# A change to a kernel

A Trainium2 kernel in Tile. Each change is traced through the code before it is run; then its result is given, and at the end why.

## The inputs

From the reference program:

~~~python
D_MODEL = 1024
BATCH = 1
SEQ = 512
DEPTH = 2
GRID_W = 64
CTX_LEN = 256
N_EVEN = (DEPTH + 1) // 2
N_ODD = DEPTH // 2
HEAD_DIM_A = 64
E_A = D_MODEL
HEADS_A = E_A // HEAD_DIM_A
E_B = D_MODEL
LORA_W = 64
LORA_A = 64
SHORT_CONV = 3
E_C = 2 * D_MODEL
CONF_CONV = 31
PROJ_EVEN = 4 * E_A + 4 * E_B
EVEN_SPLITS = [E_A, 2 * E_A, 3 * E_A, 4 * E_A, 4 * E_A + E_B, 4 * E_A + 2 * E_B, 4 * E_A + 3 * E_B]
RMS_EPS = 1e-6
LN_EPS = 1e-5
GN_EPS = 64e-5
kernel_name = "hybrid_rwkv7_shortconv_conformer_dit"
_drawn_inputs = setup_inputs
def setup_inputs(seed: int = 0) -> dict:
    key = jax.random.key(seed)
    ks = iter(jax.random.split(key, 40))
    nrm = lambda shape, s: jax.random.normal(next(ks), shape, jnp.float32) * s
    uni = lambda shape, lo, hi: jax.random.uniform(next(ks), shape, jnp.float32, lo, hi)
    D = D_MODEL
    return {
        "x": nrm((BATCH, SEQ, D), 1.0),
        "c": nrm((BATCH, D), 1.0),
        "ctx": nrm((BATCH, CTX_LEN, D), 1.0),
        "c_ctx": nrm((D,), 1.0),
        "mod_w": nrm((DEPTH, D, 3 * D), 0.5 * D ** -0.5),
        "mod_b": nrm((DEPTH, 3 * D), 0.01),
        "g_pre": 1.0 + nrm((DEPTH, D), 0.02),
        "g_post": 1.0 + nrm((DEPTH, D), 0.02),
        "ev_w_in": nrm((N_EVEN, D, PROJ_EVEN), D ** -0.5),
        "ev_w_out": nrm((N_EVEN, E_A + E_B, D), (E_A + E_B) ** -0.5),
        "ev_mu_rkv": uni((N_EVEN, 3, E_A), 0.0, 1.0),
        "ev_mu_wa": uni((N_EVEN, 2, D), 0.0, 1.0),
        "ev_w0": uni((N_EVEN, 2, E_A), -6.0, -0.5),
        "ev_w1": nrm((N_EVEN, 2, D, LORA_W), D ** -0.5),
        "ev_w2": nrm((N_EVEN, 2, LORA_W, E_A), 0.5 * LORA_W ** -0.5),
        "ev_a0": nrm((N_EVEN, 2, E_A), 0.1),
        "ev_a1": nrm((N_EVEN, 2, D, LORA_A), D ** -0.5),
        "ev_a2": nrm((N_EVEN, 2, LORA_A, E_A), 0.5 * LORA_A ** -0.5),
        "ev_k_k": 0.85 + nrm((N_EVEN, E_A), 0.05),
        "ev_k_a": 1.0 + nrm((N_EVEN, E_A), 0.05),
        "ev_r_k": nrm((N_EVEN, 2, HEADS_A, HEAD_DIM_A), 0.1),
        "ev_lnx_w": 1.0 + nrm((N_EVEN, E_A), 0.02),
        "ev_lnx_b": nrm((N_EVEN, E_A), 0.01),
        "ev_sc_w": nrm((N_EVEN, SHORT_CONV, E_B), SHORT_CONV ** -0.5),
        "od_w_in": nrm((N_ODD, D, 3 * E_C), D ** -0.5),
        "od_dw_w": nrm((N_ODD, CONF_CONV, E_C), CONF_CONV ** -0.5),
        "od_dw_b": nrm((N_ODD, E_C), 0.01),
        "od_ln_w": 1.0 + nrm((N_ODD, E_C), 0.02),
        "od_ln_b": nrm((N_ODD, E_C), 0.01),
        "od_w_out": nrm((N_ODD, E_C, D), E_C ** -0.5),
    }
def setup_inputs(seed=0):
    import zlib
    import numpy as np
    out = dict(_drawn_inputs(seed))
    spreads = {}
    factors = {'mod_b': 3.266,
     'g_pre': 3.867,
     'g_post': 6.965,
     'ev_mu_wa': 3.896,
     'ev_w1': 6.425,
     'ev_w2': 6.448,
     'ev_a0': 7.632,
     'ev_k_k': 22.088,
     'ev_k_a': 2.817,
     'ev_lnx_w': 200.0,
     'ev_lnx_b': 200.0,
     'od_dw_b': 8.0,
     'od_ln_w': 133.541,
     'od_ln_b': 200.0,
     'ctx': 3.237,
     'c_ctx': 7.036}
    for name, (base, spread) in spreads.items():
        noise = np.random.default_rng([zlib.crc32(name.encode()), seed]).standard_normal(out[name].shape)
        drawn = base * np.exp(spread * noise) if base else spread * noise
        out[name] = __import__('jax').numpy.asarray(drawn.astype(out[name].dtype))
    for name, factor in factors.items():
        out[name] = (out[name] * factor).astype(out[name].dtype)
    return out
~~~

## The kernel

This version passes the check below. Parts that the changes do not touch are left out, as marked.

~~~python
import math
TS = False
from contextlib import ExitStack, nullcontext
import concourse.bass as bass
import concourse.tile as tile
from concourse import mybir
from concourse._compat import with_exitstack
F32 = mybir.dt.float32
F32R = mybir.dt.float32r
AF = mybir.ActivationFunctionType
ALU = mybir.AluOpType
PSUM = bass.MemoryType.PSUM
DRAM = bass.MemoryType.DRAM
P = 128
D = 1024
KT = 8
SEQ = 512
CTX = 256
TOK = CTX + SEQ
NPAIR = 8
CH = 64
NCTX = CTX // CH
NLAT = SEQ // CH
NCH = NCTX + NLAT
EC = 2048
NDFT = 79
NPROD = 119
KAPPA = math.exp(-0.5)
RMS_EPS = 1e-6
LN_EPS = 1e-5
GN_EPS = 64e-5
COLS_A = [("g_pre0", 8), ("mod_b0", 24), ("c", 8), ("c_ctx", 8), ("mu_wa", 16),
          ("mu_rkv", 24), ("w0", 16), ("a0", 16), ("k_k", 8)]
COLS_B = [("k_a", 8), ("r_k", 16), ("lnx_w", 8), ("lnx_b", 8), ("sc_w", 24),
          ("mod_b1", 24), ("g_pre1", 8), ("g_post", 16)]
COLS_C = [("ln_w", 16), ("ln_b", 16)]
@with_exitstack
def kernel_body(ctx: ExitStack, tc: tile.TileContext, I: dict, out: bass.AP):
    nc = tc.nc
    V, S, G, T = nc.vector, nc.scalar, nc.gpsimd, nc.tensor
    def mm(o, lhsT, rhs, start, stop):
        return T.matmul(o, lhsT, rhs, start=start, stop=stop)
    def mm3(o, ah, al, bh, bl, start, stop):
        T.matmul(o, ah, bh, start=start, stop=False)
        T.matmul(o, ah, bl, start=False, stop=False)
        T.matmul(o, al, bh, start=False, stop=stop)
    cp = ctx.enter_context(tc.tile_pool(name="cp", bufs=1))
    dp = ctx.enter_context(tc.tile_pool(name="dp", bufs=1, space=DRAM))
    def const(name, shape, dt=F32):
        return cp.tile(shape, dt, tag=name, name=name)
# ... lines 51 to 54 left out
    G.memset(epsr[:, 2:3], GN_EPS)
    nc.sync.dma_start(ident, I["ident"])
    colsrc = {
        "g_pre0": I["g_pre"][0], "mod_b0": I["mod_b"][0], "c": I["c"][0], "c_ctx": I["c_ctx"],
# ... lines 59 to 65 left out
    colt = []
    for gi, grp in enumerate((COLS_A, COLS_B, COLS_C)):
        colt.append(const(f"cols{gi}", [P, sum(n for _, n in grp)]))
        off = 0
        for nm, n in grp:
            colpos[nm] = (gi, off, n)
            off += n
    def col(nm, j, n=1):
        gi, off, _ = colpos[nm]
        return colt[gi][:, off + j : off + j + n]
    s2 = const("s2", [P, KT, 2])
    modc0 = const("modc0", [P, 16, 2])
    gsc0 = const("gsc0", [P, 8, 2])
    gate0 = const("gate0", [P, 8])
    modc1 = const("modc1", [P, 24])
    gsc1 = const("gsc1", [P, 8])
    hcol = const("hcol", [P, 80])
    ysp = dp.tile([16, P, SEQ], F32, tag="ysp", name="ysp")
    psp = dp.tile([NPAIR, 4, P, SEQ], F32, tag="psp", name="psp")
    x1d = dp.tile([4, P, D], F32, tag="x1d", name="x1d")
    gvd = dp.tile([2, D], F32, tag="gvd", name="gvd")
    ps = ctx.enter_context(tc.tile_pool(name="ps", bufs=1, space=PSUM))
    w_in = I["ev_w_in"][0]
    wo = I["ev_w_out"][0]
    ORDER = list(range(8, 16)) + list(range(8))
    env = {}
    def bank(name, tag):
        return ps.tile([P, 512], F32, tag=tag, name=name, bufs=2 if tag in ("at", "zo") else 1)
    def hilo(src, raw, hi, lo, eng=nc.sync):
        dst = raw if len(src.shape) == 2 else raw.rearrange("p (k c) -> p k c", c=src.shape[2])
        eng.dma_start(dst, src)
        S.copy(hi, raw)
        V.tensor_tensor(out=lo, in0=raw, in1=hi, op=ALU.subtract)
        return hi, lo
    def out_step(acc, k, n, yh, yl, wh, wl):
        for m in range(2):
            ms = slice(m * P, (m + 1) * P)
            mm3(acc[m][n], yh[:, ms], yl[:, ms], wh, wl, k == ORDER[0], k == ORDER[-1])
    with ExitStack() as l0:
        flip = {"mm": 0, "at": 0, "seq": ("at", "at")}
        def ps_mm(name):
            flip["mm"] ^= 1
            return ps.tile([P, 512], F32, tag=f"mm{flip['mm']}", name=name)
        def ps_at(name):
            tag = flip["seq"][flip["at"] % len(flip["seq"])]
            flip["at"] += 1
            return ps.tile([P, 512], F32, tag=tag, name=name, bufs=2 if tag == "at" else 1)
        def start(st, hlat, hch, hcl):
            sp = st.enter_context(tc.tile_pool(name="sp", bufs=1, reuse_waits="tile"))
            for gi, grp in enumerate((COLS_A, COLS_B, COLS_C)):
                rw = sp.tile([P, P], F32, tag=f"rows{gi}", name=f"rows{gi}")
# ... lines 117 to 134 left out
            w1c = sp.tile([P, KT, 2, 64], F32, tag="w1c", name="w1c")
            a1c = sp.tile([P, KT, 2, 64], F32, tag="a1c", name="a1c")
# ... lines 137 to 139 left out
            tokt = sp.tile([P, 6, D], F32, tag="tokt", name="tokt")
            for j in range(2):
                nc.sync.dma_start(tokt[:, j, :], I["ctx"][0, j * P : (j + 1) * P, :])
            for j in range(4):
                nc.sync.dma_start(tokt[:, 2 + j, :], I["x"][0, j * P : (j + 1) * P, :])
            mp = [ps.tile([P, 512], F32, tag=t, name=f"mp{q}", bufs=2) for q, t in enumerate(("zo", "zo", "at", "at"))]
            for kt in range(KT):
                mw = sp.tile([P, 2 * D], F32, tag="mw", name=f"mw{kt}", bufs=3)
# ... lines 148 to 150 left out
            ss = sp.tile([P, 6], F32, tag="ss", name="ss")
            hp = sp.tile([P, KT, 772], F32, tag="hp", name="hp")
# ... lines 153 to 155 left out
            rs = sp.tile([P, 6], F32, tag="rs", name="rs")
            S.activation(rs, ss, AF.Sqrt, bias=epsr[:, 0:1], scale=1.0 / D)
            V.reciprocal(rs, rs)
            for j in range(6):
                V.tensor_scalar(out=tokt[:, j, :], in0=tokt[:, j, :], scalar1=rs[:, j : j + 1], scalar2=None,
                                op0=ALU.mult)
            for c0, cn in ((0, 1), (257, 2), (771, 1)):
                G.memset(hp[:, :, c0 : c0 + cn], 0.0)
            for kt in range(KT):
                for (j0, nj, o0) in ((0, 2, 1), (2, 4, 259)):
                    pt = ps_mm(f"xt{kt}_{j0}")
                    for j in range(nj):
                        T.transpose(pt[:, j * P : (j + 1) * P], tokt[:, j0 + j, kt * P : (kt + 1) * P], ident)
                    S.copy(hp[:, kt, o0 : o0 + nj * P], pt[:, : nj * P])
            mrow = sp.tile([P, 2 * D], F32, tag="mw", name="mrow", bufs=3)[0:2]
# ... lines 171 to 180 left out
            for kt in range(KT):
                for (z, n, d0) in ((1, CTX, 1), (0, SEQ, 259)):
                    hv = hp[:, kt, d0 : d0 + n]
                    V.tensor_scalar(out=hv, in0=hv, scalar1=gsc0[:, kt, z : z + 1], scalar2=modc0[:, kt, z : z + 1],
# ... lines 185 to 189 left out
        def lora(sp, hp, w1c, a1c, lorc):
            pwl, pal = (ps.tile([P, 512], F32, tag="zo", name=n, bufs=2) for n in ("pwl", "pal"))
            pwc = ps_at("pwc")
            for kt in range(KT):
                h1 = hp[:, kt, 1:771]
                dh = sp.tile([P, 770], F32, tag="dh", name=f"dh{kt}", bufs=2)
                G.tensor_tensor(out=dh, in0=hp[:, kt, 0:770], in1=hp[:, kt, 2:772], op=ALU.add)
                V.scalar_tensor_tensor(out=dh, in0=dh, scalar=0.5, in1=h1, op0=ALU.mult, op1=ALU.subtract)
                xwa = sp.tile([P, 2 * D], F32, tag="mw", name=f"xw{kt}", bufs=3)
                for (zi, w, pl) in ((0, w1c, pwl), (1, a1c, pal)):
                    xw = xwa[:, zi * D : zi * D + 770]
                    V.scalar_tensor_tensor(out=xw, in0=dh, scalar=col("mu_wa", zi * 8 + kt), in1=h1,
                                           op0=ALU.mult, op1=ALU.add)
                    lhs = w[:, kt].rearrange("p a b -> p (a b)")
                    mm(pl, lhs, xw[:, 258:770], kt == 0, kt == KT - 1)
                    mm(pwc[:, zi * CTX : (zi + 1) * CTX], lhs, xw[:, 0:CTX], kt == 0 and zi == 0, kt == KT - 1 and zi == 1)
            S.activation(lorc[0], pwc[:, 0:CTX], AF.Tanh)
            S.activation(lorl[0], pwl, AF.Tanh)
            S.copy(lorc[1], pwc[:, CTX : 2 * CTX])
            S.copy(lorl[1], pal)
        cvp = l0.enter_context(tc.tile_pool(name="cvp", bufs=1, reuse_waits="tile"))
        H0 = cvp.tile([P, NPAIR, 2, P], F32, tag="H0", name="H0")
        ones = cvp.tile([P, 1], F32, tag="ones", name="ones")
        G.memset(ones, 1.0)
        omu = cvp.tile([P, 24], F32, tag="omu", name="omu")
        hmu = cvp.tile([P, 24], F32, tag="hmu", name="hmu")
        hka = cvp.tile([P, 8], F32, tag="hka", name="hka")
        oka = cvp.tile([P, 8], F32, tag="oka", name="oka")
        blk = cvp.tile([P, P], F32, tag="blk", name="blk")
        ctr = cvp.tile([P, P], F32, tag="ctr", name="ctr")
        maskE = cvp.tile([P, 2, P], F32, tag="maskE", name="maskE")
        scm = cvp.tile([P, NLAT * 66], F32, tag="scm", name="scm")
        unit = cvp.tile([P, 32, 16], F32, tag="unit", name="unit")
        lorl = [cvp.tile([P, SEQ], F32, tag=t, name=t) for t in ("tanhl", "xal")]
        uhs = [ps.tile([P, 512], F32, tag=f"uh{i}", name=f"uh{i}") for i in range(2)]
        for u in uhs:
            V.memset(u, 0.0)
        half = {}
        def hc(nmh, j):
            return hcol[:, half[nmh] + j : half[nmh] + j + 1]
        def w_half(src, name):
            return hilo(src, *(env["wp"].tile([P, 512], dt, tag=t, name=t + name, bufs=3)
                               for t, dt in (("wr", F32), ("wh", F32R), ("wl", F32R))))
        def load_w(cb, name):
            src = w_in[:, cb * P : (cb + 1) * P].rearrange("(k p) c -> p k c", p=P)
            return [w_half(src[:, 4 * b : 4 * b + 4, :], f"{name}{b}") for b in range(2)]
        def proj(w, o, h, n):
            for kt in range(KT):
                ks = slice(kt % 4 * P, kt % 4 * P + P)
                wh, wl = w[kt // 4]
                mm3(o, wh[:, ks], wl[:, ks], h[0][:, kt, :], h[1][:, kt, :], kt == 0, kt == KT - 1)
        def ch3(t):
            return t.rearrange("p (c x) -> p c x", x=CH)
        def tl(tag, name, n, bufs=1):
            return env["wk"].tile([P, env["n"]], F32, tag=tag, name=name, bufs=bufs)[:, :n]
        def shifted(pl, res, p, which):
            j, n = which * 8 + p, pl.shape[1]
            S.activation(res, pl, AF.Copy, scale=omu[:, j : j + 1])
            V.scalar_tensor_tensor(out=res[:, 1:n], in0=pl[:, 0 : n - 1], scalar=hmu[:, j : j + 1],
                                   in1=res[:, 1:n], op0=ALU.mult, op1=ALU.add)
            V.scalar_tensor_tensor(out=res[:, 0 : n - 1], in0=pl[:, 1:n], scalar=hmu[:, j : j + 1],
                                   in1=res[:, 0 : n - 1], op0=ALU.mult, op1=ALU.add)
        def project(p, which, ctx_too):
            nm = "rkv"[which] + str(p)
            w = load_w(which * 8 + p, nm)
            rc = None
            if ctx_too:
                pc = ps_mm("pc" + nm)[:, :CTX]
                proj(w, pc, env["hc"], CTX)
                rc = prj.tile([P, CTX], F32, tag="c" + nm[0], name="c" + nm, bufs=2)
                shifted(pc, rc, p, which)
            pl = ps_mm("pl" + nm)
            proj(w, pl, env["hl"], SEQ)
            rl = prj.tile([P, SEQ], F32, tag="spl", name="l" + nm, bufs=2)
            shifted(pl, rl, p, which)
            nc.sync.dma_start(psp[p, which], rl)
            return rc
        def state(p, lat, q0):
            n, nch = (SEQ, NLAT) if lat else (CTX, NCTX)
            return {"lat": lat, "nm": ("l" if lat else "c") + str(p), "p": p, "n": n, "nch": nch, "q0": q0}
        def prep_ctx(p, q0):
            st = state(p, False, q0)
            st["k"] = project(p, 1, True)
            st["v"] = project(p, 2, True)
            st["r"] = None
            return st
        def prep_lat(p):
            st = state(p, True, 0)
            for which in (1, 2, 0):
                t = env["wk"].tile([P, SEQ], F32, tag="rkv"[which] + "_", name="rkv"[which] + st["nm"], bufs=env["nr"])
                nc.sync.dma_start(t, psp[p, which])
                st["rkv"[which]] = t
            return st
        def prep_b(st):
            wk = env["wk"]
            p, lat, n, nch, nm, q0 = (st[x] for x in ("p", "lat", "n", "nch", "nm", "q0"))
            k_, v_, r_ = st["k"], st["v"], st["r"]
            wdt = P if lat else CH
            nq = 2 * nch
            lw = wk.tile([P, 2, P], F32, tag="lw", name="lw" + nm, bufs=2)
# ... lines 290 to 293 left out
            S.activation(sq, k_, AF.Square, scale=col("k_k", p))
            pl = ps_at("ss" + nm)[:, :n]
            mm(pl, blk, sq, True, True)
            ct = tl("tmp", "rnc" + nm, n, 3)
            V.transpose(ct, pl)
            nb = n // 32
            rq = wk.tile([P, nb], F32, tag="rnq", name="rnq" + nm, bufs=2)
            S.activation(rq, ct.rearrange("p (a b) -> p a b", b=32)[:, :, 0], AF.Sqrt)
            V.tensor_scalar(out=rq, in0=rq, scalar1=1e-12, scalar2=None, op0=ALU.max)
            V.reciprocal(rq, rq)
            rk = tl("tmp", "rr" + nm, n, 3)
# ... lines 305 to 307 left out
            UV = wk.tile([P, nch, P], F32, tag="UV", name="UV" + nm, bufs=env["nb"])
            for g in range(nch // 4):
                pv = ps_at(f"pv{nm}{g}")
                for c in range(4):
                    mm(pv[64:128, c * P : (c + 1) * P], v_[:, (4 * g + c) * CH : (4 * g + c + 1) * CH], ctr, True, True)
                S.copy(UV[64:128, 4 * g : 4 * g + 4, :], pv[64:128].rearrange("p (c x) -> p c x", x=P))
            E = wk.tile([P, 2, nq, wdt], F32, tag="E", name="E" + nm, bufs=env["nb"])
# ... lines 315 to 318 left out
            for z in range(2):
                rows = slice(64 * z, 64 * z + 64)
                tanhT, xaT = lorl if lat else env["lorc"]
                sg = env["sg"]
                pl = ps_at(f"lw{nm}{z}")[:, :n]
                mm(pl, lw[rows, 0, :], tanhT[rows, :], True, True)
                S.activation(sg[:, :, 1:65], ch3(pl), AF.Tanh, bias=hc("w0", z * 8 + p), scale=0.5)
                V.tensor_scalar(out=sg[:, :, 1:65], in0=sg[:, :, 1:65], scalar1=1.0, scalar2=None, op0=ALU.add)
                pl = ps_at(f"la{nm}{z}")[:, :n]
                mm(pl, lw[rows, 1, :], xaT[rows, :], True, True)
                a = tl("a", f"a{nm}{z}", n, 1)
                S.activation(a, pl, AF.Tanh, bias=hc("a0", z * 8 + p), scale=0.5)
                cum = wk.tile([P, nch, 66], F32, tag="P", name=f"P{nm}{z}")
                cumf = cum.rearrange("p c x -> p (c x)")
# ... lines 333 to 337 left out
                PC = wk.tile([P, nch], F32, tag=f"PC{z}", name=f"PC{nm}{z}", bufs=2 * env["nb"])
                S.copy(PC, cum[:, :, 64])
                st["PC"].append(PC)
                kd = tl("kd", f"kd{nm}{z}", n)
                V.tensor_scalar(out=kd, in0=a, scalar1=hka[:, p : p + 1], scalar2=oka[:, p : p + 1],
                                op0=ALU.mult, op1=ALU.add)
                V.tensor_tensor(out=kd, in0=kd, in1=k_, op=ALU.mult)
                if lat and z == 0:
                    V.tensor_scalar(out=bon, in0=kd, scalar1=col("r_k", p), scalar2=None, op0=ALU.mult)
                elif lat:
                    V.scalar_tensor_tensor(out=bon, in0=kd, scalar=col("r_k", 8 + p), in1=bon,
# ... lines 349 to 351 left out
                AR = wk.tile([P, nch, wdt], F32, tag="AR", name=f"AR{nm}{z}", bufs=2 * env["nb"])
                BK = wk.tile([P, nch, P], F32, tag="BK", name=f"BK{nm}{z}")
# ... lines 354 to 363 left out
                V.tensor_tensor(out=BK[:, :, CH:], in0=kdc, in1=iPr[:, :, ::-1] if z else iPr, op=ALU.mult)
                st["AR"].append(AR)
                BKt = wk.tile([P, nch, P], F32, tag="BKt", name=f"BKt{nm}{z}", bufs=2 * env["nb"])
                st["BKt"].append(BKt)
                for g in range(nch // 4):
                    u0 = z * nch + 4 * g
                    for h in range(2):
# ... lines 371 to 373 left out
                        for c in range(4):
                            cc = 4 * g + c
                            mm(pav[:, c, :], BK[hs, cc, :], AR[hs, cc, 0:wdt], True, True)
                        V.tensor_tensor(out=E[:, h, u0 : u0 + 4, :], in0=pav,
                                        in1=maskE[:, z : z + 1, 0:wdt].to_broadcast([P, 4, wdt]), op=ALU.mult)
# ... lines 379 to 388 left out
            if lat:
                pb = ps_at("pbon" + nm)
                mm(pb, blk, bon, True, True)
                V.scalar_tensor_tensor(out=bon, in0=pb, scalar=0.5, in1=v_, op0=ALU.mult, op1=ALU.mult)
                st["bv"] = bon
        def solve(sts):
            wk, Nt = env["wk"], env["Nt"]
            eng = V
            nm = sts[0]["nm"]
            X = wk.tile([P, 32, 32], F32, tag="X", name="X" + nm)
            Y = wk.tile([P, 32, 16], F32, tag="Y", name="Y" + nm)
            tmp = wk.tile([P, 256], F32, tag="xtmp", name="xtmp" + nm)
            S.copy(Y, unit)
            V.transpose(X.rearrange("p (r s) t -> p t r s", r=2),
                        Nt.rearrange("p q t -> p t q").unsqueeze(2).to_broadcast([P, 32, 2, 16]))
            for i in range(31, 0, -1):
                c0 = i // 2
                m = 16 - c0
                tv = tmp[:, : i * m].rearrange("p (a b) -> p a b", b=m)
                eng.tensor_tensor(out=tv, in0=X[:, :i, i : i + 1].to_broadcast([P, i, m]),
                                  in1=Y[:, i : i + 1, c0:].to_broadcast([P, i, m]), op=ALU.mult)
                eng.tensor_tensor(out=Y[:, :i, c0:], in0=Y[:, :i, c0:], in1=tv, op=ALU.add)
            R1 = Nt
            R2 = wk.tile([P, 16, 32], F32, tag="R2", name="R2" + nm)
            V.transpose(R1.rearrange("p q (c r) -> p c r q", r=2), Y.rearrange("p (a b) c -> p c a b", a=2))
            V.transpose(R2, R1)
            for st in sts:
                E, nch, q0, nmp = st["E"], st["nch"], st["q0"], st["nm"]
                nq = 2 * nch
                N12 = wk.tile([P, nq, 32], F32, tag="N12", name="N12" + nmp)
                Gs = N12
                S.copy(N12[64:96], E[0:32, 1, :, 32:64])
                for h in range(2):
                    for b in range(2):
                        src = R1[64 * h + 32 * b : 64 * h + 32 * b + 32, q0 : q0 + nq, :]
                        bs = slice(32 * b, 32 * b + 32)
                        V.tensor_copy(E[bs, h, :, bs], src)
                pg = ps.tile([P, 512], F32, tag="zo", name="pg" + nmp, bufs=2)
                px = ps.tile([P, 512], F32, tag="zo", name="px" + nmp, bufs=2)
                for h in range(2):
                    r1, r2 = slice(64 * h, 64 * h + 32), slice(64 * h + 32, 64 * h + 64)
                    for q in range(nq):
                        lh = N12[64:96, q, :] if h else E[0:32, 0, q, 32:64]
                        mm(pg[r2, q * 32 : q * 32 + 32], lh, R2[r1, q0 + q, :], True, True)
                    S.copy(Gs[r2], pg[r2, : nq * 32].rearrange("p (c x) -> p c x", x=32))
                for h in range(2):
                    r1, r2 = slice(64 * h, 64 * h + 32), slice(64 * h + 32, 64 * h + 64)
                    for q in range(nq):
                        mm(px[r1, q * 32 : q * 32 + 32], Gs[r2, q, :], R1[r2, q0 + q, :], True, True)
                    S.copy(E[0:32, h, :, 32:64], px[r1, : nq * 32].rearrange("p (c x) -> p c x", x=32))
        def two(t, ca, cb):
            lo, hi = min(ca, cb), max(ca, cb)
            return t[:, lo : hi + 1 : hi - lo, :]
        def scale_H(st, H, i):
            t = env["wk"].tile([P, 2, P], F32, tag="HP", name=f"HP{st['nm']}_{i}", bufs=env["nh"])
            for z in range(2):
                V.tensor_scalar(out=t[:, z, :], in0=H[:, z, :], scalar1=st["PC"][z][:, i : i + 1], scalar2=None,
                                op0=ALU.mult)
            return t
        def chain_step(st, i):
            wk = env["wk"]
            lat, nch, nm, p = st["lat"], st["nch"], st["nm"], st["p"]
            UV, E, BKt, AR, PC = st["UV"], st["E"], st["BKt"], st["AR"], st["PC"]
            W = P if lat else CH
            uh = uhs[p % 2]
            if i == 0:
                st["H"] = H0[:, p] if lat else None
                st["HP"] = scale_H(st, st["H"], 0) if lat else None
                if lat:
                    st["O"] = wk.tile([P, NLAT, P], F32, tag="Osb", name=f"Osb{p}")
            H, HP = st["H"], st["HP"]
            cs = (i, nch - 1 - i)
            zo = ps.tile([P, 2, P], F32, tag="zo", name=f"zo{nm}_{i}", bufs=2)
            for z in range(2):
                c = cs[z]
                if H is not None:
                    m_ = mm(zo[0:W, z, :], AR[z][:, c, 0:W], H[:, z, :], z == 0, False)
                    if z == 0:
                        st.setdefault("anchor", []).append(m_.ins)
                for h in range(2):
                    mm(zo[0:64, z, 64 * h : 64 * h + 64], E[64:128, h, z * nch + c, 0:CH],
                       UV[64:128, c, 64 * h : 64 * h + 64], H is None and z == 0 and h == 0, z == 1 and h == 1)
            if lat:
                Zs = st["O"][0:64, 2 * (i % 2) : 2 * (i % 2) + 2, :]
            else:
                Zs = wk.tile([64, 2, P], F32, tag="Zs", name=f"Zs{nm}_{i}", bufs=2)
            V.tensor_copy(Zs, zo[0:64])
            for z in range(2):
                for h in range(2):
                    mm(uh[0:64, z * P + 64 * h : z * P + 64 * h + 64], E[0:64, h, z * nch + cs[z], 0:CH],
                       Zs[:, z, 64 * h : 64 * h + 64], True, True)
            uv = uh[0:64, 0:256].rearrange("p (z x) -> p z x", x=P)
            if cs[1] < cs[0]:
                uv = uv[:, ::-1, :]
            S.copy(two(UV[0:64], *cs), uv)
            if not lat or i < nch - 1:
                for z in range(2):
                    c = cs[z]
                    for h in range(2):
                        hs = slice(64 * h, 64 * h + 64)
                        o = 256 + z * P + 64 * h
                        mm(uh[hs, o : o + 64], BKt[z][:, c, hs], UV[:, c, hs], True, True)
                if not lat and i == nch - 1:
                    Hn = H0[:, p]
                else:
                    Hn = wk.tile([P, 2, P], F32, tag="H", name=f"H{nm}_{i}", bufs=env["nh"])
                for z in range(2):
                    pc = PC[z][:, i : i + 1]
                    src = uh[:, 256 + z * P : 256 + (z + 1) * P]
                    if H is None:
                        V.tensor_scalar(out=Hn[:, z, :], in0=src, scalar1=pc, scalar2=None, op0=ALU.mult)
                    else:
                        V.scalar_tensor_tensor(out=Hn[:, z, :], in0=src, scalar=pc, in1=HP[:, z, :],
                                               op0=ALU.mult, op1=ALU.add)
                st["H"] = Hn
                if i < nch - (2 if lat else 1):
                    st["HP"] = scale_H(st, Hn, i + 1)
            if lat:
                for z in range(2):
                    c = cs[z]
                    for h in range(2):
                        hs = slice(64 * h, 64 * h + 64)
                        mm(zo[64:128, z, hs], E[:, h, z * nch + c, CH:], UV[:, c, hs], False, z == 1 and h == 1)
                src = zo[64:128]
                if cs[1] < cs[0]:
                    src = src[:, ::-1, :]
                dst = two(st["O"][64:128], *cs)
                if i < nch // 2:
                    S.copy(dst, src)
                else:
                    V.tensor_tensor(out=dst, in0=src, in1=dst, op=ALU.add)
        def gate(p, cb, nm):
            w = load_w(cb + p, f"{nm}{p}")
            pz = ps_mm(f"p{nm}{p}")
            proj(w, pz, env["hl"], SEQ)
            g = cvp.tile([P, SEQ], F32, tag="gz", name=f"g{nm}{p}")
            S.activation(g, pz, AF.Tanh, scale=0.5)
            V.scalar_tensor_tensor(out=g, in0=g, scalar=1.0, in1=pz, op0=ALU.add, op1=ALU.mult)
            return g
        def finish(st):
            wk, p, Osb = env["wk"], st["p"], st["O"]
            O3 = Osb[64:128].rearrange("p c (h x) -> p (c h) x", x=CH)
            sq = st["E"][64:128, 0, 0:8, :].rearrange("p c (h x) -> p (c h) x", x=CH)
            S.activation(sq, O3, AF.Square)
            rq = wk.tile([P, 16], F32, tag="orq", name=f"orq{p}")
            V.tensor_reduce(rq[64:128], sq, mybir.AxisListType.X, ALU.add)
            S.activation(rq[64:128], rq[64:128], AF.Sqrt, bias=epsr[64:128, 2:3], scale=1.0 / CH)
            V.reciprocal(rq[64:128], rq[64:128])
            V.tensor_tensor(out=O3, in0=O3, in1=rq[64:128].unsqueeze(2).to_broadcast([64, 16, CH]), op=ALU.mult)
            po = ps.tile([P, 512], F32, tag="zo", name=f"po{p}", bufs=2)
            for c in range(NLAT):
                T.transpose(po[:, c * CH : (c + 1) * CH], Osb[64:128, c, :], ident[64:128, 64:128])
            gz = wk.tile([P, SEQ], F32, tag="gz", name=f"gz{p}")
            nc.sync.dma_start(gz, psp[p, 3])
            oT = st["bv"]
            V.scalar_tensor_tensor(out=oT, in0=po, scalar=hc("lnx_w", p), in1=st["bv"], op0=ALU.mult, op1=ALU.add)
            V.scalar_tensor_tensor(out=oT, in0=oT, scalar=hc("lnx_b", p), in1=gz, op0=ALU.add, op1=ALU.mult)
            nc.sync.dma_start(ysp[p], oT)
        def fill(p):
            project(p, 0, False)
            gz = gate(p, 24, "za")
            nc.sync.dma_start(psp[p, 3], gz)
        def after(anchor):
            return tc.issue_after(anchor) if anchor is not None else nullcontext()
        def conv_branch(p, anchors=(None,) * 4):
            with after(anchors[0]):
                w = load_w(40 + p, f"cg{p}")
                pcg = ps_mm(f"pcg{p}")
                proj(w, pcg, env["hl"], SEQ)
            cg = cvp.tile([P, SEQ], F32, tag="cg", name=f"cg{p}")
            S.copy(cg, pcg)
            with after(anchors[1]):
                w = load_w(48 + p, f"xb{p}")
                pxb = ps_mm(f"pxb{p}")
                proj(w, pxb, env["hl"], SEQ)
            V.tensor_tensor(out=cx[:, :, 1:65], in0=ch3(pxb), in1=ch3(cg), op=ALU.mult)
            yb = cvp.tile([P, SEQ], F32, tag="yb", name=f"yb{p}")
            V.tensor_scalar(out=ch3(yb), in0=cx[:, :, 0:64], scalar1=hc("sc_w", p), scalar2=None, op0=ALU.mult)
            for j in (1, 2):
                V.scalar_tensor_tensor(out=ch3(yb), in0=cx[:, :, j : j + 64], scalar=hc("sc_w", 8 * j + p),
                                       in1=ch3(yb), op0=ALU.mult, op1=ALU.add)
            with after(anchors[2]):
                w = load_w(32 + p, f"bg{p}")
                pbg = ps_mm(f"pbg{p}")
                proj(w, pbg, env["hl"], SEQ)
            V.tensor_tensor(out=yb, in0=pbg, in1=yb, op=ALU.mult)
            with after(anchors[3]):
                gz = gate(p, 56, "zb")
            G.tensor_tensor(out=yb, in0=yb, in1=gz, op=ALU.mult)
            nc.sync.dma_start(ysp[8 + p], yb)
        def phase(pool, lat):
            n, nch = (SEQ, NLAT) if lat else (CTX, NCTX)
            env.update(wk=pool, n=n, nb=2 if lat else 4, nh=2 if lat else 4, nr=1)
            for nm, shape in (("sg", [P, nch, 66]), ("Nt", [P, 16, 32])):
                env[nm] = pool.tile(shape, F32, tag=nm, name=nm + str(lat))
            G.memset(env["sg"][:, :, 0:66:65], 0.0)
        hlp = l0.enter_context(tc.tile_pool(name="hlp", bufs=1, reuse_waits="tile"))
        env["wp"] = l0.enter_context(tc.tile_pool(name="wp", bufs=2, reuse_waits="tile"))
        hlat = tuple(hlp.tile([P, KT, SEQ], F32R, tag=t, name=t) for t in ("hlh", "hll"))
        cx = cvp.tile([P, NLAT, 66], F32, tag="cx", name="cx")
        G.memset(cx[:, :, 0:66:65], 0.0)
        with ExitStack() as pc_:
            hpool = pc_.enter_context(tc.tile_pool(name="hpool", bufs=1, reuse_waits="tile"))
            hch = hpool.tile([P, KT, CTX], F32R, tag="hch", name="hch")
            hcl = hpool.tile([P, KT, CTX], F32R, tag="hcl", name="hcl")
            env["hl"], env["hc"] = hlat, (hch, hcl)
            lorc = [hpool.tile([P, CTX], F32, tag=t, name=t) for t in ("tanhc", "xac")]
            prj = pc_.enter_context(tc.tile_pool(name="prj", bufs=1, reuse_waits="tile"))
            stk = ExitStack()
            first = start(stk, hlat, hch, hcl)
            V.tensor_scalar(out=omu, in0=col("mu_rkv", 0, 24), scalar1=-1.0, scalar2=1.0, op0=ALU.mult, op1=ALU.add)
            V.tensor_scalar(out=hmu, in0=col("mu_rkv", 0, 24), scalar1=0.5, scalar2=None, op0=ALU.mult)
            V.tensor_scalar(out=hka, in0=col("k_a", 0, 8), scalar1=0.5, scalar2=None, op0=ALU.mult)
            V.tensor_scalar(out=oka, in0=hka, scalar1=-1.0, scalar2=1.0, op0=ALU.mult, op1=ALU.add)
            ho = 0
            for nmh, nh in (("w0", 16), ("a0", 16), ("lnx_w", 8), ("lnx_b", 8), ("sc_w", 24)):
                V.tensor_scalar(out=hcol[:, ho : ho + nh], in0=col(nmh, 0, nh), scalar1=0.5, scalar2=None, op0=ALU.mult)
                half[nmh] = ho
                ho += nh
            NB = 2
            cur = [prep_ctx(j, 8 * j) for j in range(NB)]
            lora(*first, lorc)
            stk.close()
            pcx = pc_.enter_context(tc.tile_pool(name="pcx", bufs=1, reuse_waits="tile"))
            phase(pcx, False)
            env["lorc"] = lorc
            accs = []
            def modulate():
# ... lines 617 to 620 left out
                acc = pcx.tile([P, 512], F32, tag="macc", name=f"macc{u}", bufs=2)
                accs.append(acc)
                src = I["mod_w"][0, :, 2048 + c0 : 2560 + c0] if q == 0 else I["mod_w"][1, :, (q - 1) * D + c0 : (q - 1) * D + c0 + 512]
                for kt in range(KT):
                    mw = pcx.tile([P, 512], F32, tag="mw1", name=f"mw1_{kt}{u}", bufs=2)
                    nc.gpsimd.dma_start(mw, src[kt * P : (kt + 1) * P, :])
                    G.tensor_scalar(out=mw if kt else acc, in0=mw, scalar1=s2[:, kt, 0:1], scalar2=None, op0=ALU.mult)
                    if kt:
                        G.tensor_tensor(out=acc, in0=acc, in1=mw, op=ALU.add)
            def modulated(u, anchor):
                if not 0 <= u < 8:
                    return
                with after(anchor):
                    mq = ps_at(f"mq{u}")
                    for j in range(4):
                        mm(mq[:, j : j + 1], accs[u][:, j * P : (j + 1) * P], ones, True, True)
                q, j0 = u // 2, 4 * (u % 2)
                dst, bias = (gate0[:, j0 : j0 + 4], col("mod_b0", 16 + j0, 4)) if q == 0 else (
                    modc1[:, 8 * q - 8 + j0 : 8 * q - 4 + j0], col("mod_b1", 8 * q - 8 + j0, 4))
                V.tensor_tensor(out=dst, in0=mq[:, 0:4], in1=bias, op=ALU.add)
                modulate()
# ... lines 642 to 646 left out
            for b in range(NPAIR // NB):
                for i in range(NCTX):
                    for st in cur:
                        chain_step(st, i)
                modulated(3 * b - 2, cur[-1]["anchor"][-1])
                if b + 1 < NPAIR // NB:
                    cur = []
                    for j in range(NB):
                        cur.append(prep_ctx(NB * b + NB + j, 8 * j))
                        prep_b(cur[j])
                        modulated(3 * b + j - 1, cur[j]["last"])
                    solve(cur)
                for j in range(NB):
                    fill(NB * b + j)
            V.scalar_tensor_tensor(out=gsc1, in0=modc1[:, 8:16], scalar=1.0, in1=col("g_pre1", 0, 8),
                                   op0=ALU.add, op1=ALU.mult)
            gv = pcx.tile([P, 16], F32, tag="gv", name="gv")
            V.tensor_tensor(out=gv[:, 0:8], in0=gate0, in1=col("g_post", 0, 8), op=ALU.mult)
            V.tensor_tensor(out=gv[:, 8:16], in0=modc1[:, 16:24], in1=col("g_post", 8, 8), op=ALU.mult)
            pgv = ps_at("pgv")
            T.transpose(pgv[:16, :P], gv, ident)
            gvr = pcx.tile([16, P], F32, tag="gvr", name="gvr")
            S.copy(gvr, pgv[:16, :P])
            nc.sync.dma_start(gvd.rearrange("a (k p) -> (a k) p", p=P), gvr)
        with ExitStack() as pl_:
            plt = pl_.enter_context(tc.tile_pool(name="plt", bufs=1, reuse_waits="tile"))
            phase(plt, True)
            YT = {k: (("k_", 1), ("v_", 1), ("r_", 1), ("tmp", 3), ("tmp", 3), ("tmp", 3), ("kk", 1), ("kd", 1))[k % 8]
                  for k in range(16)}
            sts = [prep_lat(0), prep_lat(1)]
            prep_b(sts[0])
            solve(sts[0:1])
            conv_branch(0)
            def out_first(ks):
                for k in ks:
                    tag, nb = YT[k]
                    t = plt.tile([P, 512], F32R, tag=tag, name=f"y{k}_0", bufs=nb)
                    raw = env["wp"].tile([P, 512], F32, tag="wr", name=f"yr{k}", bufs=3)
                    y = hilo(ysp[k, :, 0:256], raw[:, 0:256], t[:, 0:256], t[:, 256:512], nc.gpsimd)
                    for n in range(2):
                        w = w_half(wo[k * P : (k + 1) * P, n * 512 : n * 512 + 512], f"wo0{k}{n}")
                        out_step(acc0, k, n, *y, *w)
            for p in range(NPAIR):
                for i in range(NLAT):
                    chain_step(sts[p], i)
                if p + 1 == NPAIR:
                    acc0 = [[bank(f"o{m}{n}", ("mm0", "mm1", "at", "at")[2 * m + n]) for n in range(2)] for m in range(2)]
                    out_first(ORDER[:-1])
                if p + 1 < NPAIR:
                    prep_b(sts[p + 1])
                    solve(sts[p + 1 : p + 2])
                if p + 2 < NPAIR:
                    sts.append(prep_lat(p + 2))
                finish(sts[p])
                if p + 1 < NPAIR:
                    conv_branch(p + 1, sts[p]["anchor"][0:8:2])
            out_first(ORDER[-1:])
    with ExitStack() as l1:
        lp = l1.enter_context(tc.tile_pool(name="lp", bufs=1, reuse_waits="tile"))
        BUFS = {"wz": 4, "raw": 3, "wa": 10, "wb": 10, "pt": 2, "xr": 8, "a": 4, "pr": 2}
        def lt(tag, name, dt=F32):
            return lp.tile([P, 512 if tag in ("a", "pr") else D], dt, tag=tag, name=name, bufs=BUFS[tag])
        def split(src, name, tag, n=D):
            raw = lt("raw", name + "r")[:, :n]
            if n < D:
                t = lt(tag, name, F32R)
                return hilo(src, raw, t[:, :n], t[:, n : 2 * n])
            return hilo(src, raw, lt(tag, name + "h", F32R), lt(tag, name + "l", F32R))
        def big(name, shape, dt=F32):
            return lp.tile(shape, dt, tag=name, name=name)
        def dense(name):
            flip["mm"] = (flip["mm"] + 1) % 4
            return bank(name, ("mm0", "mm1", "uh0", "uh1")[flip["mm"]])
        def outproj(m0, tags):
            acc = [[bank(f"o{m0 + m}{n}", tags[2 * m + n]) for n in range(2)] for m in range(2)]
            for k in ORDER:
                if k % 2 == 0:
                    yh, yl = split(ysp[k : k + 2, :, m0 * P : m0 * P + 256].rearrange("a p c -> p a c"), f"y{k}",
                                   "wa" if k >= 8 else "wb", 512)
                y = [t[:, k % 2 * 256 : k % 2 * 256 + 256] for t in (yh, yl)]
                wh, wl = split(wo[k * P : (k + 1) * P, :], f"wo{k}", "wz")
                for n in range(2):
                    ns = slice(n * 512, n * 512 + 512)
                    out_step(acc, k, n, *y, wh[:, ns], wl[:, ns])
            return acc
        def rstd(ssq, eps):
            S.activation(ssq[:, 2:3], ssq[:, 2:3], AF.Sqrt, bias=epsr[:, eps : eps + 1], scale=1.0 / D)
            V.reciprocal(ssq[:, 3:4], ssq[:, 2:3])
        def gate_rows(layer):
            g = lp.tile([P, D], F32, tag="gg", name=f"gg{layer}")
            nc.gpsimd.dma_start(g, gvd[layer].unsqueeze(0).to_broadcast([P, D]))
            return g
        def post(m, pss, gg):
            xr = lp.tile([P, D], F32, tag="xr", name=f"x{m}", bufs=BUFS["xr"])
            nc.gpsimd.dma_start(xr, I["x"][0, m * P : (m + 1) * P, :])
            ssq = lp.tile([P, 4], F32, tag="ssq", name=f"ssqa{m}", bufs=4)
            t = lp.tile([P, D], F32, tag="pt", name=f"pta{m}", bufs=2)
# ... lines 744 to 751 left out
            V.tensor_tensor(out=xr, in0=xr, in1=t, op=ALU.add)
            nc.sync.dma_start(x1d[m], xr)
            return xr
        h1h = big("h1h", [P, KT, SEQ], F32R)
        h1l = big("h1l", [P, KT, SEQ], F32R)
        def norm(m, x1):
            ssq = lp.tile([P, 4], F32, tag="ssq", name=f"ssqb{m}", bufs=4)
            xn = lp.tile([P, D], F32, tag="pt", name=f"xn{m}", bufs=2)
            S.activation(xn, x1, AF.Square, accum_out=ssq[:, 2:3])
            rstd(ssq, 0)
            V.tensor_scalar(out=xn, in0=x1, scalar1=ssq[:, 3:4], scalar2=None, op0=ALU.mult)
            for k4 in range(2):
                pt = bank(f"h1t{m}{k4}", "at")
# ... lines 765 to 792 left out
        for n in range(4):
            dww = lt("pr", f"dww{n}")
            nc.gpsimd.dma_start(dww[:31], I["od_dw_w"][0, :, n * 512 : n * 512 + 512])
            pw = bank(f"pwh{n}", "at")
            mm(pw[:NPROD], dft, dww[:31], True, True)
            S.copy(What[:, n * 512 : n * 512 + 512], pw[:NPROD])
        nc.gpsimd.dma_start(What[NPROD - 1 : NPROD, :], I["od_dw_b"])
        cres = [[lp.tile([P, D], F32, tag="xr", name=f"cres{m}{q}", bufs=BUFS["xr"]) for q in range(2)] for m in range(4)]
# ... lines 801 to 833 left out
        for m in range(4):
            mv = lp.tile([P, 4], F32, tag="mv", name=f"mv{m}", bufs=2)
# ... lines 836 to 873 left out
        ssqs = [lp.tile([P, 4], F32, tag="ssq", name=f"ssqc{m}", bufs=4) for m in range(4)]
        svs = [lp.tile([P, 2, 512], F32, tag="pt", name=f"sv{q}", bufs=2) for q in range(2)]
        KEEP = 4
# ... lines 877 to 880 left out
            def go(j, m):
                yh, yl = ys[j]
                ms = slice(m * P, (m + 1) * P)
                wh, wl = (t[:, (j % 2) * 512 : (j % 2) * 512 + 512] for t in wf[j // 2])
                mm3(acc[m], yh[:, ms], yl[:, ms], wh, wl, j == 0, j == 15)
# ... lines 886 to 956 left out
_INS = ["x", "c", "ctx", "c_ctx", "mod_w", "mod_b", "g_pre", "g_post", "ev_w_in", "ev_w_out", "ev_mu_rkv",
        "ev_mu_wa", "ev_w0", "ev_w1", "ev_w2", "ev_a0", "ev_a1", "ev_a2", "ev_k_k", "ev_k_a", "ev_r_k",
        "ev_lnx_w", "ev_lnx_b", "ev_sc_w", "od_w_in", "od_dw_w", "od_dw_b", "od_ln_w", "od_ln_b", "od_w_out"]
def kernel(**inputs):
# ... lines 961 to 969 left out
    for name, a in every.items():
        a = _np.ascontiguousarray(a)
        arrays[f"in_{name}_dram"] = a
        aps[name] = nc.dram_tensor(f"in_{name}_dram", a.shape, _mybir.dt.from_np(a.dtype), kind="ExternalInput").ap()
    out = nc.dram_tensor("out_0_dram", (1, SEQ, D), F32, kind="ExternalOutput").ap()
# ... lines 975 to 979 left out
~~~

## The check

Each version is built for the chip and then run in the instruction-level simulator with its race detector on. The run must end, and the outputs must be finite and agree with the reference within bounds. A version can fail by a data race, a semaphore race, a deadlock, NaN or inf, wrong values, a read of memory that it has not written, or a refusal by the build. The simulator fills memory that was never written with NaN and refuses most reads of bytes that still belong to an earlier tile. Tile gives a tile its slot at its first write; tiles of one tag take their slots in the order in which the code first writes them, while other ready work may be reordered; a deadlock over slots is found when the kernel is built.

## Change 1, to the kernel above

~~~diff
--- before.py
+++ after.py
@@ -1,5 +1,6 @@
 import math
 TS = False
+ANC = (0, 7, 1, 3, 5, 6)
 from contextlib import ExitStack, nullcontext
 import concourse.bass as bass
 import concourse.tile as tile
@@ -81,7 +82,7 @@
     gsc1 = const("gsc1", [P, 8])
     hcol = const("hcol", [P, 80])
     ysp = dp.tile([16, P, SEQ], F32, tag="ysp", name="ysp")
-    psp = dp.tile([NPAIR, 4, P, SEQ], F32, tag="psp", name="psp")
+    psp = dp.tile([NPAIR, 2, P, SEQ], F32, tag="psp", name="psp")
     x1d = dp.tile([4, P, D], F32, tag="x1d", name="x1d")
     gvd = dp.tile([2, D], F32, tag="gvd", name="gvd")
     ps = ctx.enter_context(tc.tile_pool(name="ps", bufs=1, space=PSUM))
@@ -249,36 +250,41 @@
                                    in1=res[:, 1:n], op0=ALU.mult, op1=ALU.add)
             V.scalar_tensor_tensor(out=res[:, 0 : n - 1], in0=pl[:, 1:n], scalar=hmu[:, j : j + 1],
                                    in1=res[:, 0 : n - 1], op0=ALU.mult, op1=ALU.add)
-        def project(p, which, ctx_too):
+        def project(p, which):
             nm = "rkv"[which] + str(p)
             w = load_w(which * 8 + p, nm)
-            rc = None
-            if ctx_too:
-                pc = ps_mm("pc" + nm)[:, :CTX]
-                proj(w, pc, env["hc"], CTX)
-                rc = prj.tile([P, CTX], F32, tag="c" + nm[0], name="c" + nm, bufs=2)
-                shifted(pc, rc, p, which)
+            pc = ps_mm("pc" + nm)[:, :CTX]
+            proj(w, pc, env["hc"], CTX)
+            rc = prj.tile([P, CTX], F32, tag="c" + nm[0], name="c" + nm, bufs=2)
+            shifted(pc, rc, p, which)
             pl = ps_mm("pl" + nm)
             proj(w, pl, env["hl"], SEQ)
             rl = prj.tile([P, SEQ], F32, tag="spl", name="l" + nm, bufs=2)
             shifted(pl, rl, p, which)
-            nc.sync.dma_start(psp[p, which], rl)
+            nc.sync.dma_start(psp[p, which - 1], rl)
             return rc
         def state(p, lat, q0):
             n, nch = (SEQ, NLAT) if lat else (CTX, NCTX)
             return {"lat": lat, "nm": ("l" if lat else "c") + str(p), "p": p, "n": n, "nch": nch, "q0": q0}
         def prep_ctx(p, q0):
             st = state(p, False, q0)
-            st["k"] = project(p, 1, True)
-            st["v"] = project(p, 2, True)
+            st["k"] = project(p, 1)
+            st["v"] = project(p, 2)
             st["r"] = None
             return st
-        def prep_lat(p):
+        def after(anchor):
+            return tc.issue_after(anchor) if anchor is not None else nullcontext()
+        def prep_lat(p, anchor=None):
             st = state(p, True, 0)
-            for which in (1, 2, 0):
-                t = env["wk"].tile([P, SEQ], F32, tag="rkv"[which] + "_", name="rkv"[which] + st["nm"], bufs=env["nr"])
-                nc.sync.dma_start(t, psp[p, which])
-                st["rkv"[which]] = t
+            t = {w: env["wk"].tile([P, SEQ], F32, tag=w + "_", name=w + st["nm"]) for w in "kvr"}
+            for i, w in enumerate("kv"):
+                nc.sync.dma_start(t[w], psp[p, i])
+            st.update(t)
+            with after(anchor):
+                w = load_w(p, st["nm"] + "r")
+                pl = ps_mm(f"plr{p}")
+                proj(w, pl, env["hl"], SEQ)
+            shifted(pl, st["r"], p, 0)
             return st
         def prep_b(st):
             wk = env["wk"]
@@ -517,11 +523,11 @@
                     S.copy(dst, src)
                 else:
                     V.tensor_tensor(out=dst, in0=src, in1=dst, op=ALU.add)
-        def gate(p, cb, nm):
+        def gate(p, cb, nm, pool):
             w = load_w(cb + p, f"{nm}{p}")
             pz = ps_mm(f"p{nm}{p}")
             proj(w, pz, env["hl"], SEQ)
-            g = cvp.tile([P, SEQ], F32, tag="gz", name=f"g{nm}{p}")
+            g = pool.tile([P, SEQ], F32, tag="gz", name=f"g{nm}{p}")
             S.activation(g, pz, AF.Tanh, scale=0.5)
             V.scalar_tensor_tensor(out=g, in0=g, scalar=1.0, in1=pz, op0=ALU.add, op1=ALU.mult)
             return g
@@ -538,18 +544,11 @@
             po = ps.tile([P, 512], F32, tag="zo", name=f"po{p}", bufs=2)
             for c in range(NLAT):
                 T.transpose(po[:, c * CH : (c + 1) * CH], Osb[64:128, c, :], ident[64:128, 64:128])
-            gz = wk.tile([P, SEQ], F32, tag="gz", name=f"gz{p}")
-            nc.sync.dma_start(gz, psp[p, 3])
+            gz = st["gz"]
             oT = st["bv"]
             V.scalar_tensor_tensor(out=oT, in0=po, scalar=hc("lnx_w", p), in1=st["bv"], op0=ALU.mult, op1=ALU.add)
             V.scalar_tensor_tensor(out=oT, in0=oT, scalar=hc("lnx_b", p), in1=gz, op0=ALU.add, op1=ALU.mult)
             nc.sync.dma_start(ysp[p], oT)
-        def fill(p):
-            project(p, 0, False)
-            gz = gate(p, 24, "za")
-            nc.sync.dma_start(psp[p, 3], gz)
-        def after(anchor):
-            return tc.issue_after(anchor) if anchor is not None else nullcontext()
         def conv_branch(p, anchors=(None,) * 4):
             with after(anchors[0]):
                 w = load_w(40 + p, f"cg{p}")
@@ -573,7 +572,7 @@
                 proj(w, pbg, env["hl"], SEQ)
             V.tensor_tensor(out=yb, in0=pbg, in1=yb, op=ALU.mult)
             with after(anchors[3]):
-                gz = gate(p, 56, "zb")
+                gz = gate(p, 56, "zb", cvp)
             G.tensor_tensor(out=yb, in0=yb, in1=gz, op=ALU.mult)
             nc.sync.dma_start(ysp[8 + p], yb)
         def phase(pool, lat):
@@ -656,8 +655,6 @@
                         prep_b(cur[j])
                         modulated(3 * b + j - 1, cur[j]["last"])
                     solve(cur)
-                for j in range(NB):
-                    fill(NB * b + j)
             V.scalar_tensor_tensor(out=gsc1, in0=modc1[:, 8:16], scalar=1.0, in1=col("g_pre1", 0, 8),
                                    op0=ALU.add, op1=ALU.mult)
             gv = pcx.tile([P, 16], F32, tag="gv", name="gv")
@@ -689,6 +686,9 @@
             for p in range(NPAIR):
                 for i in range(NLAT):
                     chain_step(sts[p], i)
+                an = sts[p]["anchor"]
+                with after(an[ANC[0]]):
+                    sts[p]["gz"] = gate(p, 24, "za", plt)
                 if p + 1 == NPAIR:
                     acc0 = [[bank(f"o{m}{n}", ("mm0", "mm1", "at", "at")[2 * m + n]) for n in range(2)] for m in range(2)]
                     out_first(ORDER[:-1])
@@ -696,10 +696,10 @@
                     prep_b(sts[p + 1])
                     solve(sts[p + 1 : p + 2])
                 if p + 2 < NPAIR:
-                    sts.append(prep_lat(p + 2))
+                    sts.append(prep_lat(p + 2, an[ANC[1]]))
                 finish(sts[p])
                 if p + 1 < NPAIR:
-                    conv_branch(p + 1, sts[p]["anchor"][0:8:2])
+                    conv_branch(p + 1, [an[x] for x in ANC[2:]])
             out_first(ORDER[-1:])
     with ExitStack() as l1:
         lp = l1.enter_context(tc.tile_pool(name="lp", bufs=1, reuse_waits="tile"))
~~~

### Trace

1. The hunks in order.
- `ANC = (0, 7, 1, 3, 5, 6)` is added: indices into an anchor list.
- `psp` shrinks from 4 to 2 planes per pair (DRAM).
- `project` loses `ctx_too` and stores to `psp[p, which - 1]`. `prep_ctx` calls it with 1 and 2.
- `after` moves above `prep_lat`. `prep_lat` loads k and v from `psp`, then computes r with `load_w` (tags wr/wh/wl, 3 slots each), a `ps_mm` bank and `shifted` into tag `r_`.
- `gate` takes a pool. `finish` reads `st["gz"]`. `fill` is gone, with its calls.
- The latent loop calls `gate(p, 24, "za", plt)`, passes `an[7]` to `prep_lat(p + 2)` and four anchors to `conv_branch`.

2. DRAM indices. Does every read of `psp` match a write? `project(p, 1)` writes plane 0 with k, and `project(p, 2)` writes plane 1 with v. `prep_lat` enumerates "kv": i=0 goes to k and i=1 to v. `prep_ctx` runs for p = 0, 1 through `cur`, then NB*b+2+j for b = 0, 1, 2, giving 2..7. All 16 planes are written before the latent phase. No access to plane 2 or 3 remains in the printed lines: `project` stores to `psp[p, which - 1]` with which 1 or 2, `prep_lat` reads planes 0 and 1, and the `psp[p, 3]` pair is removed. Planes agree.

3. Values of r. The old `fill` called `project(p, 0, False)`: `load_w(0*8 + p)`, `proj` against `env["hl"]`, `shifted(..., p, 0)`. The new code uses `load_w(p, ...)`, the same `proj` and `shifted(pl, st["r"], p, 0)`. `pl.shape[1]` is 512, so columns 1..511 and 0..510 get the neighbour terms and the first activation covers all 512. The result goes straight to `st["r"]`, a [P, SEQ] tile. The loop name `w` is a letter until `w = load_w(...)` rebinds it, after its last use as a key; `st.update(t)` stores keys k, v, r. Same arithmetic as before.

4. Lifetimes. Do the operands outlive the context phase? `hlat` is in `hlp`, `omu` and `hmu` in `cvp`, the weight ring in `env["wp"]`; all three pools are entered on `l0`, which encloses `pl_`. `prj` belongs to `pc_`, but `prep_lat` does not touch it. `env["hc"]` is only used by `project`, which runs only inside `pc_`. Closed.

5. Anchors. `chain_step` appends one when `H is not None` and z is 0. For a latent pair H is `H0[:, p]` at i=0 and `st["H"]` afterwards, so there are 8 entries. Indices 0, 7, 1, 3, 5, 6 are valid; `ANC[2:]` has the four that `conv_branch` needs. Every anchor is traced before the blocks that use it, since all 8 steps precede `gate`, so each edge points backward. `prep_lat(0)` and `prep_lat(1)` pass None and take `nullcontext()`.

6. First trips with one `r_` slot. `prep_lat(0)` writes r0 from a bank, say A. `prep_lat(1)` fills bank B, but its `shifted` must wait until r0 is released by the readers in `prep_b(sts[0])`. Can `prep_b(0)` or `solve` need bank B or the weight ring? Printed lines of `prep_b` use `ps_at`, and `solve` uses "zo". Its left-out lines cannot be read; the printed uses show no mm bank. The three matmul groups for plr1 consume the weights without r1, so the wr/wh/wl slots free as well. `conv_branch(0)` then takes A for pcg0 and B for pxb0; B waits on plr1's drain, hence on `prep_b(0)`, which waits on neither. k1 and v1 DMAs wait on k0 and v0 readers as in a ring of one. No cycle.

7. Middle trip, p=3. `gate(3)` takes one mm bank, freed by `conv_branch(3)` from trip 2, and the plt `gz` slot, freed by `finish(2)`. Then comes `prep_b(4)`, then `prep_lat(5, an[7])`: plr5 takes the other bank and r5 waits for the readers of r4 in `prep_b(4)`. Suppose `prep_b(4)` needs a slot that `finish(3)` frees: `finish(3)` needs gz3, which depends on `gate(3)`, traced before plr5 and using the other bank and earlier ring entries. It does not wait for plr5. `conv_branch(4)` comes last in the mm and weight orders and so now effectively follows plr5; chain steps of pair 3 do not use its products. It may cost time, but makes no loop.

8. The gz tile. Who writes it before `finish`? `gate` does the activation from pz, then the V multiply, in the same trip; `finish(p)` reads `st["gz"]`. Tag `gz` in `plt` was already a [P, SEQ] FP32 tile, and `cvp` keeps its own for "zb", so the two never share a slot. In `finish` both SBUF inputs, oT and gz, start at partition 0. In `gate` and `shifted` only one tensor input is in PSUM, within the Trainium skill's limit of one for VectorE.

9. Last trip, p=7. `gate(7)` is written before `acc0` claims mm0, mm1 and two "at" slots. pz7 drains into gz7, whose slot `finish(6)` released. So acc0's mm0 and mm1 wait on ordinary drains. No `prep_lat` runs at p=6 or 7. `out_first(ORDER[:-1])` puts y2 and y10 in `r_`; r7's last readers are in `prep_b(7)`, traced at p=6. ysp[0..6] and ysp[8..15] are written by then. `finish(7)` uses a "zo" bank and gz7, neither held by acc0. `finish(7)` then stores ysp[7] for the final `out_first`.

10. Bank parity afterwards. `dense` continues `flip["mm"]` modulo 4. Old calls to `ps_mm`: 16 (xt) + 32 (k, v) + 8 (r) + 8 (za) + 32 (conv) = 96. New: 16 + 32 + 8 + 8 + 32 = 96. Parity at the end is unchanged, so the second layer's tags are too. `ps_at` calls are unchanged.

11. Ordering and space. New matmuls on mm banks interleave with chain matmuls in zo and uh banks. Each `proj` opens its group with start on its own bank, so no other group's has_written bits are cleared. The drains by ScalarE and then VectorE read one bank; the Trainium skill calls simultaneous access a collision, and Tile's same-bank dependencies serialize the pair. Slots: `k_`, `v_`, `r_` keep one buffer (default bufs=1 in `plt`, formerly `nr=1`). No pool grows; the prj ring only loses users.

12. Weighing. No certain or schedule-dependent fault was found. The riskiest new access is the write of r(p+2) into the single `r_` slot while a mm bank is held; it closes because `prep_b(p + 1)` with its at banks and `solve` with its zo banks precede it and need no mm bank. The remaining doubt lies in left-out lines of `prep_b` and the slot search at build time. The forecast is a pass.

Verdict before the run: it passes the check (chance of passing: 88 in 100).

### Result

The version passed the check.

## Why change 1 passed

A near version deadlocked:

~~~text
DeadlockException: Deadlock detected!
Tile pza7_10988 (needed by I-10989, InstMatmult from kernel.py::45) is waiting for a slot of tag 'mm0' of pool 'ps' (bufs=1); all of that tag's slots are held by o00_10537.
If the tiles on a line above must be live at the same time, raise bufs= for their tag or give some of them another tag.
  line 975, in kernel: with _tile.TileContext(nc, schedule_with_timeline_sim=TS) as tc:
~~~

From that version to this one:

~~~diff
--- before.py
+++ after.py
@@ -687,4 +687,7 @@
                 for i in range(NLAT):
                     chain_step(sts[p], i)
+                an = sts[p]["anchor"]
+                with after(an[ANC[0]]):
+                    sts[p]["gz"] = gate(p, 24, "za", plt)
                 if p + 1 == NPAIR:
                     acc0 = [[bank(f"o{m}{n}", ("mm0", "mm1", "at", "at")[2 * m + n]) for n in range(2)] for m in range(2)]
@@ -693,7 +696,4 @@
                     prep_b(sts[p + 1])
                     solve(sts[p + 1 : p + 2])
-                an = sts[p]["anchor"]
-                with after(an[ANC[0]]):
-                    sts[p]["gz"] = gate(p, 24, "za", plt)
                 if p + 2 < NPAIR:
                     sts.append(prep_lat(p + 2, an[ANC[1]]))
~~~

The place most likely to break is the last trip, p=7. `acc0` claims mm0, mm1 and both "at" slots. Its sums stay open across the ring of `k` until `k == ORDER[-1]`, which is k=7. That last step reads `ysp[7]`, which `finish(sts[7])` stores only after reading `gz = st["gz"]`. So `gate(7)` must get its bank before `acc0` does.

Here `sts[p]["gz"] = gate(p, 24, "za", plt)` stands above `acc0 = ...`. pza7 is the 96th `ps_mm` call, hence mm0. It drains into gz7 and frees mm0 for o00.

The near version wrote the gate after `out_first(ORDER[:-1])`. Its message says pza7 waits for a slot of 'mm0' held by o00. The code closes the circle: o00 is not released before its k=7 matmuls, these wait for `ysp[7]`, `finish(7)` waits for gz7, and gz7 waits for pza7.

The rule comes from the check's text and the message: tiles of one tag get slots in the order in which the code first writes them, and mm0 has one. The earlier kernel was protected because `fill` computed the gate in the context phase and `finish` only loaded `psp[p, 3]`.

On a chip. No chip run of this version is shown, and a pass in the simulator leaves that open.

The trace in hindsight. The forecast was right. Step 9 decided it: the gate of pair 7 comes before `acc0` claims mm0, and `finish(7)` needs no bank that `acc0` holds. It did not spell out that `acc0` stays open until `ysp[7]` arrives.

Step 6 is false in "The three matmul groups for plr1": `proj` makes one accumulation group of 8 `mm3` calls, 24 matmuls.

Step 12 named the `r_` write as the riskiest access; the near run points to the mm0 order. Steps 6 and 7 rested partly on left-out lines of `prep_b`. The pass settles for this build that no slot cycle arises there. Step 10's 96 calls recount correctly and agree with 'mm0' in the message.

To carry over. When a tile's computation moves into a loop whose last trip claims the same one-slot PSUM tags for long accumulators, check that it is written before the claim if the accumulators' last input depends on it.
